# A change to a kernel

A Trainium2 kernel in raw Bass. Each change is traced through the code before it is run; then its result is given, and at the end why.

## The inputs

From the reference program:

~~~python
D_MODEL = 2048
BATCH = 1
SEQ = 512
DEPTH = 2
GRID_W = 64
HEAD_DIM = 128
A_HEADS = 8
A_KV_HEADS = 2
B_HEADS = 4
B_Q_LORA = 512
B_KV_LORA = 256
B_NOPE = 128
B_ROPE = 64
B_V = 128
C_HEADS = 4
WIN_ROWS = 8
WIN_COLS = 16
D_MIX = A_HEADS * HEAD_DIM + B_HEADS * B_V + C_HEADS * HEAD_DIM
Q_BLOCK = 128
ROPE_THETA = 10000.0
NORM_EPS = 1e-6
IN_SPLITS = (
    A_HEADS * HEAD_DIM,
    A_KV_HEADS * HEAD_DIM,
    A_KV_HEADS * HEAD_DIM,
    A_HEADS * HEAD_DIM,
    B_Q_LORA,
    B_KV_LORA,
    B_ROPE,
    B_HEADS * B_V,
    C_HEADS * HEAD_DIM,
    C_HEADS * HEAD_DIM,
    C_HEADS * HEAD_DIM,
    C_HEADS * HEAD_DIM,
)
D_IN = sum(IN_SPLITS)
D_MIX_2 = D_MODEL
EPS = 1e-6
SWA_HEAD_DIM = 64
SWA_HEADS = D_MIX_2 // 2 // SWA_HEAD_DIM
SWA_KV_HEADS = 4
SWA_GROUP = SWA_HEADS // SWA_KV_HEADS
SWA_WIDTH = SWA_HEADS * SWA_HEAD_DIM
SWA_KV_WIDTH = SWA_KV_HEADS * SWA_HEAD_DIM
WINDOW = 128
ROT_DIM = SWA_HEAD_DIM // 4
ROPE_THETA_2 = 500000.0
SG_GROUPS = 8
def setup_inputs(seed=0):
    out = dict(first_inputs(seed))
    for name, value in second_inputs(seed + 1).items():
        if name != "x":
            out[name + "_2"] = value
    return out
def setup_inputs(seed=0):
    import zlib
    import numpy as np
    out = dict(_drawn_inputs(seed))
    spreads = {}
    factors = {'b_mod_2': 4.894,
     'g_post_2': 4.7,
     'swa_sinks_2': 37.338,
     'sg_b_2': 4.845,
     'sg_ln_g_2': 8.0,
     'sg_ln_b_2': 47.18,
     'gla_b_gate_2': 6.691,
     'gla_norm_g_2': 5.774}
    for name, (base, spread) in spreads.items():
        noise = np.random.default_rng([zlib.crc32(name.encode()), seed]).standard_normal(out[name].shape)
        drawn = base * np.exp(spread * noise) if base else spread * noise
        out[name] = __import__('jax').numpy.asarray(drawn.astype(out[name].dtype))
    for name, factor in factors.items():
        out[name] = (out[name] * factor).astype(out[name].dtype)
    return out
~~~

## The kernel

This version passes the check below. Parts that the changes do not touch are left out, as marked.

~~~python
from contextlib import ExitStack
import numpy as np
import concourse.bass as bass
from concourse import mybir
F32 = mybir.dt.float32
F32R = mybir.dt.float32r
I32 = mybir.dt.int32
ALU = mybir.AluOpType
ACT = mybir.ActivationFunctionType
AX = mybir.AxisListType
P = 128
SEQ = 512
TT = SEQ // P
DM = 2048
KC = DM // P
PW = 512
ND = KC // 2
RS, RH = 2, 4
NOUT = DM // PW
NIN, NIN2 = 12, 11
NINS = NIN, NIN2
NP, NP2 = NIN + NOUT, NIN2 + NOUT
# ... lines 23 to 25 left out
B_Q, B_KV, B_NOPE, B_ROPE, B_V = 512, 256, 128, 64, 128
# ... lines 27 to 29 left out
B_CKV_W = B_KV + B_ROPE
# ... lines 31 to 38 left out
MASKED = -1e30
S_H, S_KV, S_D, ROT = 16, 4, 64, 16
S_SC = S_D ** -0.5
# ... lines 42 to 47 stand in the diff
class Count:
    def __init__(self, sem, per, credit=0):
        self.sem, self.per, self.credit = sem, per, credit
        self.made = 0
    def at(self, blk, l, n):
        return l * self.per[blk] + (self.credit + n + (2 * self.per[0] if blk else 0))
# ... lines 54 to 58 left out
def tables():
    t = np.arange(SEQ)
    row, col = t // GRID_W, t % GRID_W
    def axial(width):
        n = width // 2
# ... lines 64 to 71 left out
        return np.ascontiguousarray(out.reshape(2, TT, P, width).transpose(2, 0, 1, 3))
# ... lines 73 to 78 left out
def tables_2():
# ... lines 80 to 89 left out
    for n in range(LEVELS):
        half = CHUNK >> (n + 1)
        m = t // (2 * half) * (2 * half) + half - 1
        sums[:, n, :] = ((u > m) & (u <= t)) | ((u > t) & (u <= m))
        masks[:, n, :] = (u // (2 * half) == t // (2 * half)) & (u // half % 2 == 0) & (t // half % 2 == 1)
# ... lines 95 to 100 left out
def build(nc, io, only_first=False):
    with ExitStack() as ctx:
# ... lines 103 to 106 left out
        sb_at = {}
        def sb(name, shape, dt=F32, at=None):
            size = int(np.prod(shape[1:])) * 4
            offset = place[0] if at is None else at
            t = nc.alloc_sbuf_tensor_at(name, shape, dt, offset=offset, align_bytes=4)
            if at is None:
                sb_at[name] = offset
                place[0] += size
                assert place[0] <= base + arena_bytes, (name, place[0] - base)
            return t
# ... lines 117 to 122 left out
        whi = sb("whi", [P, RH, 2, PW], F32R)
        wlo = sb("wlo", [P, RH, 2, PW], F32R)
        zone_at = place[0]
# ... lines 126 to 132 stand in the diff
        rows = sb("rows", [P, P])
        cols = sb("cols", [P, 96])
        csil = sb("csil", [P, KC])
        ctmp = sb("ctmp", [P, KC])
        ones = sb("ones", [P, 2])
# ... lines 138 to 144 left out
        wmod_at = sb_at["wmod"]
# ... lines 146 to 154 left out
        mv = sb("mv", [P, TT, 2], at=wmod_at + 2304)
        decay = sb("decay", [P, 2, 8], at=wmod_at + 2336)
        es = sb("es", [P, 4], at=wmod_at + 2400)
# ... lines 158 to 163 stand in the diff
            size = int(np.prod(shape))
            names = "abcd"[:len(shape)]
            v = of[:, first:first + size]
            if len(shape) == 1:
                return v
            return v.rearrange(f"p ({' '.join(names)}) -> p {' '.join(names)}",
                               **{n: s for n, s in zip(names, shape)})
        xs = view(0, TT, DM)
# ... lines 172 to 175 left out
        bank = [ctx.enter_context(nc.psum_tensor(f"bank{i}", [P, 512], F32)) for i in range(8)]
        LIN, JOB, OUTB, SCORE, TURN = bank[0:4], bank[0:2], bank[2:4], bank[4:6], bank[6:8]
# ... lines 178 to 180 left out
        MSUM = bank[7]
        rpb_dram = nc.dram_tensor("rpb_pad", (2 * C_H * RPB_R, RPB_P), F32, kind="Internal").ap()
# ... lines 183 to 188 left out
        def count(name, per1, per2=None, credit=0):
            return Count(sem(name), (per1, per1 if per2 is None else per2), credit)
# ... lines 191 to 198 left out
        w_landed = [count(f"w_landed{s}", 16 * NP * ND // RS, 16 * NP2 * ND // RS) for s in range(RS)]
        hi_done = count("hi_done", NP * ND, NP2 * ND)
        lo_done = count("lo_done", NP * ND, NP2 * ND, credit=RS)
        w_used = count("w_used", NP * (ND - 1), NP2 * (ND - 1), credit=RH - 1)
        lin_done = count("lin_done", NP * TT, NP2 * TT, credit=1)
        lin_free = [count(f"lin_free{t}", NP, NP2, credit=1) for t in range(TT)]
        xp_done = count("xp_done", 2 * KC)
        xp_hi = count("xp_hi", 2 * KC)
        xp_free = count("xp_free", 2 * KC, credit=4)
        J1, J2 = 46, 39
        job_done = count("job_done", J1, J2)
        job_ev = count("job_ev", J1, J2, credit=2)
        score_done = count("score_done", UNITS)
        max_done = count("max_done", UNITS)
        exp_done = count("exp_done", UNITS, credit=2)
        turn_done = count("turn_done", UNITS, credit=4)
        pt_done = count("pt_done", UNITS, credit=2)
        pv_done = count("pv_done", UNITS, credit=4)
        fin_done = count("fin_done", UNITS, credit=2)
        sq_done = count("sq_done", TT + TT * NOUT, TT + TT * NOUT)
        tanh_done = count("tanh_done", 16, 16)
        prep = count("prep", 15, 18, credit=TT)
# ... lines 221 to 242 left out
        ajob_ev = count("ajob_ev", 0, 17, credit=2)
# ... lines 244 to 252 left out
        end_in = count("end_in", 16, 16)
        gain_in = count("gain_in", 16, 16 * 3)
        x_saved = count("x_saved", 16 * TT)
# ... lines 256 to 262 stand in the diff
        aside = {}
        def apart(eng):
            if eng not in aside:
                aside[eng] = sem(f"aside{len(aside)}")
            eng.sem_inc(aside[eng], 1)
        block = ctx.enter_context(nc.Block())
        qT_c, kT_c, v_c = view(ZT, C_H, SEQ), view(ZK, C_H, SEQ), view(ZV, TT, PW)
        g_c = view(ZQ, C_H, GM, GRID_W)
        q_a, kv_a = view(ZQ, TT, A_H * HD), view(ZV, TT, 2 * A_KV * HD)
        qT_a, kT_a = view(ZT, 4, SEQ), view(ZK, A_KV, SEQ)
        cq_b, ckv_b = view(ZQ, TT, B_Q), view(ZV, TT, B_CKV_W)
        wuq, wukv = view(PP, 4, 768), view(ZK, 2, 1024)
# ... lines 275 to 294 left out
        BR_C = dict(name="C", first=0, heads=C_H, scores=scores_c, v=lambda h, kt: v_c[:, kt, h * HD:(h + 1) * HD],
                    y=Y_C, j0=1)
        BR_A = dict(name="A", first=16, heads=A_H, scores=scores_a,
                    v=lambda h, kt: kv_a[:, kt, (A_KV + h // 4) * HD:(A_KV + h // 4 + 1) * HD], y=0, j0=9)
        BR_B = dict(name="B", first=48, heads=B_H, scores=scores_b, v=lambda h, kt: v_b[:, kt, h * HD:(h + 1) * HD],
                    y=Y_B, j0=19)
        def turn_job(srcs, width, dst, scale=1.0):
            return ("turn", srcs, width, dst, scale)
# ... lines 303 to 313 left out
        JOBS_B1 = [turn_job([cq_b[:, t, tok(r)] for t in range(TT)], P, cqT[:, r, :], cols[:, B_QC + r:B_QC + r + 1])
# ... lines 315 to 317 left out
                  [turn_job([ckv_b[:, t, B_KV:B_CKV_W] for t in range(TT)], B_ROPE, kpT[0:B_ROPE, :])]
# ... lines 319 to 330 left out
        qT_s, kT_s = view(ZT, 4, SEQ), view(ZK, S_KV, SEQ)
# ... lines 332 to 336 left out
        BR_S = dict(name="S", first=0, heads=S_H, scores=scores_s, y=0, j0=1, blk=1,
# ... lines 338 to 350 left out
        qk_g, vv_g = view(ZV, TT, 2, G_H * G_DK), view(ZK, TT, G_H * G_DV)
# ... lines 352 to 374 left out
        def _(sp):
            def double(blk, l, p, j, w, col, width=PW):
                sp.wait_ge(lo_done.sem, lo_done.at(blk, l, p * ND + j + 1 - RS))
                apart(sp)
# ... lines 379 to 398 stand in the diff
            for t in range(TT):
                sp.dma_start(Y[:, t, :], x_in[:, t, :]).then_inc(boot_x[t], 16)
            sp.wait_ge(boot_pe, 1)
            with sp.Fori(0, 2) as l:
                sp.dma_start(rows[0:KC, :], io["norm_pre"][bass.ds(l, 1), :].rearrange("o (k p) -> (o k) p", p=P))\
                  .then_inc(small_in.sem, 16)
                sp.dma_start(rows[KC:KC + 4, :], io["b_q_norm"][bass.ds(l, 1), :].rearrange("o (k p) -> (o k) p", p=P))\
# ... lines 406 to 412 stand in the diff
                sp.wait_ge(g_built.sem, g_built.at(0, l, 16 * 2 * C_H))
                apart(sp)
# ... lines 415 to 421 stand in the diff
                apart(sp)
                sp.dma_start(view(PP + 3072, 2 * TT * HD), io["rope_a"].rearrange("p a t d -> p (a t d)"))\
                  .then_inc(a_in.sem, 16)
# ... lines 425 to 431 stand in the diff
                apart(sp)
                sp.dma_start(view(PP, 4, 768), io["b_w_uq"][bass.ds(l, 1)].rearrange("o (k p) n -> p (o k) n", p=P))\
                  .then_inc(b_in.sem, 16)
                sp.dma_start(view(ZK, 2, 1024), io["b_w_ukv"][bass.ds(l, 1)].rearrange("o (k p) n -> p (o k) n", p=P))\
# ... lines 436 to 438 left out
                in_panel(l, 10, B_CKV0, B_CKV_W)
                in_panel(l, 11, B_G0)
                out_panel(0, l, NIN, io["w_out"], 0, LEAD)
                sp.wait_ge(fin_done.sem, fin_done.at(0, l, UNITS))
                apart(sp)
                spread(view(ZT, DM), io["norm_post"][bass.ds(l, 1), :], gain_in)
                out_panel(0, l, NIN, io["w_out"], LEAD)
# ... lines 446 to 452 stand in the diff
            sp.wait_ge(mod_added.sem, mod_added.at(0, 2, 0))
            apart(sp)
# ... lines 455 to 460 left out
            def rows_in(first, src):
                n = src.shape[-1] // P
                sp.dma_start(rows[first:first + n, :], src.rearrange("o (k p) -> (o k) p", p=P)).then_inc(small_in.sem, 16)
            with sp.Fori(0, 2) as l:
                one = bass.ds(l, 1)
                sp.wait_ge(job_ev.sem, job_ev.at(1, l, 0))
                apart(sp)
# ... lines 468 to 474 left out
                apart(sp)
# ... lines 476 to 478 left out
                with sp.Fori(0, 3) as p:
                    for j in range(ND):
                        double(1, l, p, j, io["w_in_2"], p * PW)
                with sp.Fori(3, 7) as p:
# ... lines 483 to 487 left out
                apart(sp)
# ... lines 489 to 494 left out
                with sp.Fori(8, 11) as p:
# ... lines 496 to 498 left out
                apart(sp)
                sp.dma_start(gsum, io["gla_sums"]).then_inc(gla_in.sem, 16)
                sp.dma_start(gmasks, io["gla_masks"]).then_inc(gla_in.sem, 16)
                out_panel(1, l, NIN2, io["w_out_2"], 0, LEAD)
                sp.wait_ge(prep.sem, prep.at(1, l, Y_READY + 1))
                apart(sp)
                spread(view(ZT, DM), mod_dram[one, 2 * DM:3 * DM], gain_in)
                spread(view(ZV, DM), io["b_mod_2"][one, 2 * DM:3 * DM], gain_in)
                spread(view(ZK, DM), io["g_post_2"][one, :], gain_in)
                out_panel(1, l, NIN2, io["w_out_2"], LEAD)
                sp.wait_ge(x_saved.sem, x_saved.at(1, l, 16 * TT))
                apart(sp)
                sp.dma_start(xs, x_dram).then_inc(end_in.sem, 16)
                with sp.Fori(NIN2 + 1, NP2) as p:
                    out_panel(1, l, p, io["w_out_2"])
            sp.wait_ge(x_saved.sem, x_saved.at(1, 2, 16 * TT))
            apart(sp)
        @block.tensor
        def _(pe):
            def panel(blk, l, p, width=PW, src=None, n0=0):
                if src is not None:
# ... lines 520 to 525 stand in the diff
                        hi_w, lo_w = whi[:, j % RH, a, 0:width], wlo[:, j % RH, a, 0:width]
                        if src is not None:
                            pe.wait_ge(xp_free.sem, xp_free.at(blk, l, n0 + k + 1))
                            if k + 4 < KC:
                                turns(blk, l, n0, k + 4, src)
                        for t in range(TT):
                            if k == 0:
                                pe.wait_ge(lin_free[t].sem, lin_free[t].at(blk, l, p))
                            out = LIN[t][:, 0:width]
                            hi_x, lo_x = act_hi[:, k, tok(t)], act_lo[:, k, tok(t)]
                            pe.matmul(out, hi_x, lo_w, start=(k == 0), stop=False)
                            pe.matmul(out, hi_x, hi_w, start=False, stop=False)
                            mm = pe.matmul(out, lo_x, hi_w, start=False, stop=(k == KC - 1))
                            if k == KC - 1:
                                mm.then_inc(lin_done.sem, 1)
                    if j < ND - 1:
                        mm.then_inc(w_used.sem, 1)
            def turns(blk, l, n0, k, src):
                if src is xs and k % (KC // 2) == 0:
                    pe.wait_ge(prep.sem, prep.at(blk, l, XS_READY + (2 * k // KC + 1) * TT))
                pe.wait_ge(xp_free.sem, xp_free.at(blk, l, n0 + k + 1 - 4))
                for t in range(TT):
                    tr = pe.transpose(XP[k % 4][:, tok(t)], src[:, t, tok(k)], ident[:, :])
                tr.then_inc(xp_done.sem, 1)
            def job(blk, l, n, jb):
                kind, parts, width, dst, scale = jb
                pe.wait_ge(job_ev.sem, job_ev.at(blk, l, n + 1 - 2))
                apart(pe)
                if kind == "turn":
                    for t, src in enumerate(parts):
                        mm = pe.transpose(JOB[n % 2][0:width, t * src.shape[0]:(t + 1) * src.shape[0]], src,
                                          ident[0:src.shape[0], 0:src.shape[0]])
                else:
                    for r, (lhs, rhs) in enumerate(parts):
                        mm = pe.matmul(JOB[n % 2][0:lhs.shape[-1], 0:width], lhs, rhs, start=(r == 0), stop=(r == len(parts) - 1))
                mm.then_inc(job_done.sem, 1)
            def score(blk, l, br, i):
                u = br["first"] + i
# ... lines 564 to 569 left out
            def turn(blk, l, br, i):
                u = br["first"] + i
# ... lines 572 to 576 left out
            def pv(blk, l, br, i):
                u = br["first"] + i
# ... lines 579 to 585 left out
            def attention(blk, l, br, early=None):
# ... lines 587 to 594 left out
                    if i >= 3:
                        pv(blk, l, br, i - 3)
                pe.wait_ge(fin_done.sem, fin_done.at(blk, l, br["first"] + n))
# ... lines 598 to 607 stand in the diff
            pe.sem_inc(w_used.sem, w_used.credit)
            pe.sem_inc(mod_sum.sem, mod_sum.credit)
            pe.sem_inc(lin_done.sem, lin_done.credit)
            pe.sem_inc(turn_done.sem, turn_done.credit)
            pe.sem_inc(pv_done.sem, pv_done.credit)
# ... lines 613 to 615 left out
            pe.wait_ge(boot_dve, 1)
            with pe.Fori(0, 2) as l:
                pe.wait_ge(small_in.sem, small_in.at(0, l, 48))
# ... lines 619 to 639 stand in the diff
                    job(0, l, j0 + n, jb)
                def next_queries(h):
                    if h + 1 < A_H:
# ... lines 643 to 653 stand in the diff
                    job(0, l, n, jb)
                    n += 1
                pe.wait_ge(b_in.sem, b_in.at(0, l, 48))
# ... lines 657 to 661 left out
                for jb in JOBS_B3:
                    job(0, l, n, jb)
                    n += 1
# ... lines 665 to 673 stand in the diff
                    mm = pe.matmul(OUTB[n % 2][:, c:c + w], lhs, rhs, start=True, stop=True)
                mm.then_inc(ajob_done.sem, 1)
            def decay_sums(l, n, level, pr):
                ajob(l, n, [(gsum[:, level, :], la[:, 2 * pr + i, :], i * 256, 256) for i in range(2)])
            def level_turns(l, g, level, t):
# ... lines 679 to 683 left out
                for w in range(2):
                    for hp in range(2):
                        src = qk_g[:, t, w, tok(hp)] if level == LEVELS else qke[:, s % 2, t % 2, w, tok(hp)]
                        mm = pe.transpose(TURN[g % 2][:, tok(2 * w + hp)], src, ident[:, :])
                mm.then_inc(gt_done.sem, 1)
            def level_scores(l, g):
# ... lines 690 to 694 left out
                for hp in range(2):
                    for e in range(2):
                        half = slice(e * G_DK, (e + 1) * G_DK)
                        mm = pe.matmul(LEVEL[g % 2][e][:, tok(hp)], qkT[half, g % 2, 2 + hp, :], qkT[half, g % 2, hp, :],
                                       start=True, stop=True)
                mm.then_inc(gs_done.sem, 1)
            def gla(l):
# ... lines 702 to 722 left out
                for c in range(7):
                    t, half = c // 2, slice(c % 2 * CHUNK, (c % 2 + 1) * CHUNK)
                    pe.wait_ge(job_ev.sem, job_ev.at(1, l, 32 + c + 1 - 2))
                    apart(pe)
                    for hp in range(2):
                        for e in range(2):
                            h = 2 * hp + e
                            mm = pe.matmul(JOB[c % 2][e * G_DK:(e + 1) * G_DK, tok(hp)],
                                           kt_g[half, t, h * G_DK:(h + 1) * G_DK], vv_g[half, t, tok(h)],
# ... lines 732 to 762 left out
            with pe.Fori(0, 2) as l:
# ... lines 764 to 798 left out
                panel(1, l, NIN2, src=Y, n0=KC)
                apart(pe)
                with pe.Fori(NIN2 + 1, NP2) as p:
                    panel(1, l, p)
        @block.scalar
        def _(act):
            def split_hi(blk, l, p, j, width=PW):
# ... lines 806 to 808 left out
                act.activation(whi[:, j % RH, :, 0:width], stage[:, j % RS, :, 0:width], ACT.Copy)\
                   .then_inc(hi_done.sem, 1)
            def panel(blk, l, p, take, width=PW, after=True, next_width=PW, between=None, turned=None):
                if turned:
                    for k in range(2 * LEAD):
                        turned(k)
                for j in range(LEAD, ND):
                    split_hi(blk, l, p, j, width)
                    if turned:
                        turned(2 * j)
                        turned(2 * j + 1)
                    if between:
                        between(j)
                if after:
                    for j in range(LEAD):
                        split_hi(blk, l, p + 1, j, next_width)
                if take:
                    take(l, p)
            def take_copy(dst, width=PW, blk=0):
                def go(l, p):
                    for t in (0, 2):
                        act.wait_ge(lin_done.sem, lin_done.at(blk, l, p * TT + t + 1))
                        act.activation(dst(t, p), LIN[t][:, 0:width], ACT.Copy).then_inc(lin_free[t].sem, 1)
                return go
            def take_tanh(blk=0):
                def go(l, p):
                    for t in range(TT):
# ... lines 836 to 838 left out
                        act.activation(tanh_tmp[:, t % 2, :], LIN[t][:, :], ACT.Tanh, scale=0.5)\
                           .then_inc(tanh_done.sem, 1)
                return go
            def mod_row_out(l, p):
                act.wait_ge(mod_sum.sem, mod_sum.at(0, l, p + 1))
                act.wait_ge(mod_row.sem, mod_row.at(0, l, 16 * p))
                act.activation(mrow[:, :], MSUM[0:1, :], ACT.Copy).then_inc(mod_ev.sem, 1)
                act.wait_ge(mod_ev.sem, mod_ev.at(0, l, p + 1))
# ... lines 847 to 853 stand in the diff
                    if blk == 0:
                        act.wait_ge(boot_x[t], 16)
                    act.dma_start(x_dram[:, t, :], Y[:, t, :]).then_inc(x_saved.sem, 16)
                    act.activation(xs[:, t, :], Y[:, t, :], ACT.Square, accum_out=ss[:, t:t + 1])\
# ... lines 858 to 871 left out
            def exp(blk, l, br, i):
                u = br["first"] + i
                act.wait_ge(max_done.sem, max_done.at(blk, l, u + 1))
                act.wait_ge(turn_done.sem, turn_done.at(blk, l, u + 1 - 4))
                kw = dict(bias=nmx[:, u % 4, 1:2])
                if br["name"] == "A":
                    kw["scale"] = rsq[:, i % 4, i // 4:i // 4 + 1]
                elif br["name"] != "B":
                    kw["scale"] = -1.0
                w = P * len(tiles_of(br, i))
                act.activation(probs[:, u % 4, 0:w], SCORE[u % 2][:, 0:w], ACT.Exp, accum_out=sm[:, u % 4:u % 4 + 1], **kw)\
# ... lines 883 to 886 left out
            def take_turn(blk, l, br, i):
                u = br["first"] + i
# ... lines 889 to 899 left out
            def out_panel(blk, l, p, after, turned=None):
                panel(blk, l, p, None, after=after, turned=turned)
# ... lines 902 to 908 stand in the diff
            act.sem_inc(ajob_ev.sem, ajob_ev.credit)
            act.sem_inc(mod_row.sem, mod_row.credit)
            act.sem_inc(pt_done.sem, pt_done.credit)
            act.wait_ge(boot_pe, 1)
            act.activation(ctmp[:, :], JOB[0][:, 0:KC], ACT.Tanh, scale=0.5).then_inc(boot_act, 1)
            with act.Fori(0, 2) as l:
# ... lines 915 to 918 left out
                in_panel(l, 0, take_copy(lambda t, p: view(0, TT, PW)[:, t, :]), turned=turned_hi(0, l, 0, cols))
                in_panel(l, 1, take_copy(lambda t, p: view(2048, TT, PW)[:, t, :]))
# ... lines 921 to 930 stand in the diff
                in_panel(l, 10, take_copy(lambda t, p: ckv_b[:, t, :], B_CKV_W), width=B_CKV_W)
# ... lines 932 to 940 stand in the diff
                    if j == 5:
                        act.wait_ge(angles_done.sem, angles_done.at(1, l, 1))
# ... lines 943 to 945 left out
            def gelu_between(l):
                def go(j):
# ... lines 948 to 954 left out
                    if j % 2 == 0:
                        act.activation(gelu_tmp, x.rearrange("p t n -> p (t n)"), ACT.Square).then_inc(gelu_act.sem, 1)
# ... lines 957 to 988 left out
            with act.Fori(0, 2) as l:
# ... lines 990 to 993 left out
                panel(1, l, 0, take_copy(lambda t, p: q_s[:, t, 0:PW], blk=1), turned=turned_mod(l))
                panel(1, l, 1, take_copy(lambda t, p: q_s[:, t, PW:2 * PW], blk=1), between=sines(l))
                panel(1, l, 2, take_copy(lambda t, p: kv_s[:, t, :], blk=1))
                with act.Fori(3, 7) as p:
                    panel(1, l, p, take_tanh(1))
                act.wait_ge(sink_in.sem, sink_in.at(1, l, 16))
                attention(1, l, BR_S)
                with act.Fori(7, 9) as p:
                    panel(1, l, p, take_copy(lambda t, p: zone[:, bass.ds(ZQ + (p - 7) * 2048 + t * PW, PW)], blk=1))
# ... lines 1003 to 1017 left out
        def _(dve):
            def split_lo(blk, l, p, j, width=PW):
# ... lines 1020 to 1023 left out
                dve.tensor_tensor(wlo[:, j % RH, :, 0:width], stage[:, j % RS, :, 0:width],
                                  whi[:, j % RH, :, 0:width].bitcast(F32), ALU.subtract).then_inc(lo_done.sem, 1)
            def panel(blk, l, p, take, width=PW, after=True, next_width=PW, between=None, turned=None):
                if turned:
                    for k in range(2 * LEAD):
                        turned(k)
                for j in range(LEAD, ND):
                    split_lo(blk, l, p, j, width)
                    if turned:
                        turned(2 * j)
                        turned(2 * j + 1)
                    if between:
                        between(j)
                if after:
                    for j in range(LEAD):
                        split_lo(blk, l, p + 1, j, next_width)
                if take:
                    take(l, p)
            def take_copy(dst, width=PW, blk=0):
                def go(l, p):
                    for t in (1, 3):
                        dve.wait_ge(lin_done.sem, lin_done.at(blk, l, p * TT + t + 1))
                        dve.tensor_copy(dst(t, p), LIN[t][:, 0:width]).then_inc(lin_free[t].sem, 1)
# ... lines 1047 to 1055 left out
            def rsqrt(blk, l, n, width):
                v, y, a = (nv[:, i, 0:n] for i in range(3))
                dve.wait_ge(dve_link.sem, dve_link.now(blk, l))
                dve.tensor_scalar(v, ss[:, 0:n], 1.0 / width, EPS, ALU.mult, ALU.add).then_inc(dve_link.next(), 1)
# ... lines 1060 to 1062 left out
                dve.tensor_scalar(y.bitcast(I32), a.bitcast(I32), -1, 0x5F3759DF, ALU.mult, ALU.add).then_inc(dve_link.next(), 1)
                for i in range(3):
# ... lines 1065 to 1070 left out
                    dve.scalar_tensor_tensor(out=out, in0=a, scalar=1.5, in1=y, op0=ALU.add, op1=ALU.mult).then_inc(dve_link.next(), 1)
# ... lines 1072 to 1096 left out
            def take_job(blk, l, n, jb):
                kind, parts, width, dst, scale = jb
                dve.wait_ge(job_done.sem, job_done.at(blk, l, n + 1))
                if kind == "turn":
                    src = JOB[n % 2][0:width, 0:sum(s.shape[0] for s in parts)]
                else:
                    src = JOB[n % 2][:, 0:width]
                if isinstance(scale, float) and scale == 1.0:
                    dve.tensor_copy(dst, src).then_inc(job_ev.sem, 1)
                else:
                    dve.tensor_scalar(dst, src, scale, None, ALU.mult).then_inc(job_ev.sem, 1)
            def row_max(blk, l, br, i):
# ... lines 1109 to 1112 left out
                if br["name"] == "C":
                    bias = g_c[:, h, 6 - 2 * t:14 - 2 * t, :].rearrange("p m k -> p (m k)")
                    apart(dve)
                    dve.tensor_tensor_reduce(s, s, bias, 1.0, 3.0e38, ALU.add, ALU.min, nm).then_inc(max_done.sem, 1)
# ... lines 1117 to 1120 left out
                elif br["name"] == "S":
                    w = P * len(tiles_of(br, i))
                    apart(dve)
                    dve.tensor_tensor_reduce(s[:, 0:w], s[:, 0:w], band[:, 2 * P - w:2 * P], 1.0, sinks[:, h:h + 1],
                                             ALU.add, ALU.min, nm).then_inc(max_done.sem, 1)
                else:
                    dve.tensor_reduce(nm, s, AX.X, ALU.max, negate=True).then_inc(max_done.sem, 1)
            def finish(blk, l, br, i):
# ... lines 1129 to 1132 left out
                if br["name"] == "S":
                    total = den[:, u % 4:u % 4 + 1]
                    dve.tensor_tensor(total, sm[:, u % 4:u % 4 + 1], es[:, u % 4:u % 4 + 1], ALU.add).then_inc(dve_link.next(), 1)
# ... lines 1136 to 1150 left out
            def out_panel(blk, l, p, after, between=None, turned=None):
                panel(blk, l, p, None, after=after, between=between, turned=turned)
                for t in range(TT):
                    dve.wait_ge(sq_done.sem, sq_done.at(blk, l, TT + (p - NINS[blk]) * TT + t + 1))
                    dve.tensor_tensor(Y[:, t, bass.ds((p - NINS[blk]) * PW, PW)], LIN[t][:, :],
                                      zone[:, bass.ds(ZT + (p - NINS[blk]) * PW, PW)], ALU.mult).then_inc(lin_free[t].sem, 1)
            def residual(blk, l):
                dve.tensor_reduce(ss[:, 0:TT], ss[:, TT:TT + TT * NOUT].rearrange("p (t q) -> p t q", t=TT), AX.X, ALU.add).then_inc(dve_link.next(), 1)
                rsqrt(blk, l, TT, DM)
                dve.wait_ge(end_in.sem, end_in.at(blk, l, 16))
                for t in range(TT):
                    dve.scalar_tensor_tensor(out=Y[:, t, :], in0=Y[:, t, :], scalar=rs[:, t:t + 1], in1=xs[:, t, :],
                                             op0=ALU.mult, op1=ALU.add).then_inc(prep.sem, 1)
# ... lines 1164 to 1175 left out
            def a_sums(l, t):
# ... lines 1177 to 1186 left out
                dve.tensor_reduce(ss[:, t * nh:(t + 1) * nh], sq, AX.X, ALU.add).then_inc(dve_link.next(), 1)
# ... lines 1188 to 1223 left out
            def b_between(l):
                junk = view(ZT + 1024, PW)
                def go(j):
                    if j == 2:
                        for t in range(TT):
                            dve.wait_ge(lin_free[t].sem, lin_free[t].at(0, l, 11))
                        for t in range(TT):
                            for x, o in ((cq_b[:, t, :], 0), (ckv_b[:, t, 0:B_KV], TT)):
                                dve.tensor_tensor_reduce(junk[:, 0:x.shape[-1]], x, x, float(B_Q // x.shape[-1]), 0.0,
                                                         ALU.mult, ALU.add, ss[:, o + t:o + t + 1]).then_inc(dve_link.next(), 1)
# ... lines 1234 to 1247 left out
            dve.sem_inc(lo_done.sem, lo_done.credit)
            for c in lin_free:
                dve.sem_inc(c.sem, c.credit)
            for c in (xp_free, job_ev, fin_done, prep):
                dve.sem_inc(c.sem, c.credit)
            dve.wait_ge(boot_act, 1)
            dve.scalar_tensor_tensor(out=csil[:, :], in0=ctmp[:, :], scalar=1.0, in1=JOB[0][:, 0:KC],
                                     op0=ALU.add, op1=ALU.mult).then_inc(boot_dve, 1)
# ... lines 1256 to 1323 left out
            def angles(l):
# ... lines 1325 to 1327 left out
                def go(j):
# ... lines 1329 to 1351 left out
                    dve.tensor_scalar(cosine, prod, -1.0, np.pi / 2, ALU.mult, ALU.add).then_inc(angles_done.sem, 1)
                return go
            def swa_rope(l):
# ... lines 1355 to 1360 left out
                for x, n, o in ((q_s, S_H, 0), (kv_s[:, :, 0:S_KV * S_D], S_KV, 2048)):
# ... lines 1362 to 1371 left out
                    if n == S_H:
                        dve.tensor_tensor(x2, t3, t4, ALU.add).then_inc(dve_link.next(), 1)
                dve.wait_ge(dve_link.sem, dve_link.now(1, l))
                dve.tensor_tensor(x2, t3, t4, ALU.add).then_inc(prep.sem, 1)
            def gelu_between(l):
                def go(j):
# ... lines 1378 to 1384 left out
                    if j % 2 == 0:
                        dve.tensor_scalar(gelu_tmp, gelu_tmp, GELU_A, 1.0, ALU.mult, ALU.add).then_inc(dve_link.next(), 1)
# ... lines 1387 to 1425 left out
            def spatial(l):
# ... lines 1427 to 1432 left out
                for n in range(4):
                    dve.wait_ge(job_done.sem, job_done.at(1, l, 23 + n + 1))
                    for i in range(2):
                        g = 2 * n + i
                        tmp = view(PP + (n % 2) * PW + i * 256, TT, SG_C)
                        src = JOB[(23 + n) % 2][:, i * 256:(i + 1) * 256].rearrange("p (t c) -> p t c", t=TT)
# ... lines 1439 to 1450 left out
            def gla(l):
                dve.wait_ge(job_done.sem, job_done.at(1, l, 28))
                dve.tensor_copy(cgT[0:G_RANK, :], JOB[1][0:G_RANK, :]).then_inc(job_ev.sem, 1)
                for pr in range(2):
                    dve.wait_ge(job_done.sem, job_done.at(1, l, 28 + pr + 1))
                    dve.tensor_tensor(lg[:, pr * 512:(pr + 1) * 512].rearrange("p (t n) -> p t n", t=2),
                                      JOB[pr % 2][:, :].rearrange("p (t n) -> p t n", t=2),
                                      over(gate_b, 2), ALU.add).then_inc(job_ev.sem, 1)
# ... lines 1459 to 1528 left out
                for t in range(TT):
# ... lines 1530 to 1533 left out
                    for e in range(2):
                        half = og[:, t, :, :].rearrange("p (h e) v -> p h e v", e=2)[:, :, e, :]
# ... lines 1536 to 1544 left out
                    dve.tensor_reduce(ss[:, t * G_H:(t + 1) * G_H], osq, AX.X, ALU.add).then_inc(dve_link.next(), 1)
# ... lines 1546 to 1555 left out
            with dve.Fori(0, 2) as l:
# ... lines 1557 to 1560 left out
                dve.tensor_tensor(cols[:, 32:48], cols[:, 32:48], cols[:, 64:80], ALU.add).then_inc(dve_link.next(), 1)
                dve.tensor_tensor(cols[:, 16:32], cols[:, 16:32], cols[:, 48:64], ALU.add).then_inc(dve_link.next(), 1)
                dve.tensor_scalar(bias_c[:, :], cols[:, 80:88], 0.5, None, ALU.mult).then_inc(dve_link.next(), 1)
                dve.wait_ge(dve_link.sem, dve_link.now(1, l))
                dve.scalar_tensor_tensor(out=cols[:, 0:16], in0=cols[:, 32:48], scalar=1.0, in1=cols[:, 0:16],
                                         op0=ALU.add, op1=ALU.mult).then_inc(dve_link.next(), 1)
# ... lines 1567 to 1569 left out
                panel(1, l, 0, take_copy(lambda t, p: q_s[:, t, 0:PW], blk=1), turned=turned_mod(l))
                panel(1, l, 1, take_copy(lambda t, p: q_s[:, t, PW:2 * PW], blk=1), between=angles(l))
                panel(1, l, 2, take_copy(lambda t, p: kv_s[:, t, :], blk=1))
                dve.wait_ge(x_saved.sem, x_saved.at(1, l, 16 * TT))
                panel(1, l, 3, take_gate(lambda p: 0, lambda p: 0, 1), between=lambda j: swa_rope(l) if j == 4 else None)
                with dve.Fori(4, 7) as p:
                    panel(1, l, p, take_gate(lambda p: (p - 3) * PW, lambda p: p - 3, 1))
# ... lines 1577 to 1586 left out
                with dve.Fori(7, 9) as p:
                    panel(1, l, p, take_copy(lambda t, p: zone[:, bass.ds(ZQ + (p - 7) * 2048 + t * PW, PW)], blk=1))
                panel(1, l, 9, take_copy(lambda t, p: view(ZV, TT, PW)[:, t, :], blk=1), between=gelu_between(l))
                panel(1, l, 10, take_copy(lambda t, p: vv_g[:, t, :], blk=1), between=norm_between(l))
# ... lines 1591 to 1595 left out
                def gains(j):
                    if j == ND - 1:
                        g = view(ZT, DM)
                        dve.wait_ge(gain_in.sem, gain_in.at(1, l, 48))
                        dve.tensor_tensor(g, g, view(ZV, DM), ALU.add).then_inc(dve_link.next(), 1)
                        dve.wait_ge(dve_link.sem, dve_link.now(1, l))
                        dve.tensor_tensor(g, g, view(ZK, DM), ALU.mult).then_inc(dve_link.next(), 1)
                        dve.wait_ge(dve_link.sem, dve_link.now(1, l))
                out_panel(1, l, NIN2, True, gains, turned=turned_lo(1, l, KC, 0.5))
                with dve.Fori(NIN2 + 1, NP2 - 1) as p:
                    out_panel(1, l, p, True)
                out_panel(1, l, NP2 - 1, False)
# ... lines 1608 to 1610 left out
        def _(pool):
            pool.sem_inc(mod_used.sem, mod_used.credit)
            pool.memset(ident[:, :], 0.0).then_inc(boot_pool, 1)
            pool.memset(ones[:, :], 1.0).then_inc(boot_pool, 1)
            pool.memset(view(ZV, RPB_P + 1), 0.0).then_inc(boot_pool, 4)
            pool.wait_ge(boot_pool, 6)
            pool.affine_select(out=ident[:, :], in_=ident[:, :], compare_op=ALU.not_equal, fill=1.0,
                               base=0, pattern=[[-1, P]], channel_multiplier=1).then_inc(boot_pool, 1)
# ... lines 1619 to 1625 stand in the diff
                    if k == 0:
                        pool.wait_ge(mod_sum.sem, mod_sum.at(0, l, p))
                    apart(pool)
                    pool.tensor_scalar(mprod[:, :], wmod[:, k % 2, :], csil[:, k:k + 1], 0.0, ALU.mult, ALU.add)\
                        .then_inc(mod_used.sem, 1)
# ... lines 1631 to 1639 stand in the diff
                    for rr in range(2):
                        src = bass.AP(tensor=rpb_dram.tensor,
                                      offset=((l * C_H + h) * RPB_R + 1 - rr) * RPB_P + GRID_W - 1,
                                      ap=[[RPB_P, GM], [-1, GRID_W], [1, GRID_W]])
                        pool.dma_start(g_dram[l, rr * GRID_W:(rr + 1) * GRID_W, h].rearrange("c m k -> m c k"), src)\
                            .then_inc(g_built.sem, 16)
# ... lines 1646 to 1659 stand in the diff
                    if level == 0:
                        continue
                    n = pr * 12 + (level - 1) * 2 + i
# ... lines 1663 to 1666 left out
                    pool.tensor_tensor(acc, acc, stmp[:, g % 2, :, :], ALU.add).then_inc(ga_done.sem, 1)
INPUTS = ["x", "norm_pre", "norm_post", "w_in", "a_q_norm", "a_k_norm", "b_q_norm", "b_kv_norm", "b_w_uq", "b_w_ukv",
          "c_rpb", "w_out", "c_2", "positions_2", "w_mod_2", "b_mod_2", "g_pre_2", "g_post_2", "w_in_2", "w_out_2",
# ... lines 1670 to 1680 left out
    io = {name: nc.dram_tensor(f"in_{name}", a.shape, mybir.dt.from_np(a.dtype), kind="ExternalInput").ap()
          for name, a in arrays.items()}
# ... lines 1683 to 1686 left out
~~~

## The check

Each version is built for the chip and then run in the instruction-level simulator with its race detector on. The run must end, and the outputs must be finite and agree with the reference within bounds. A version can fail by a data race, a semaphore race, a deadlock, NaN or inf, wrong values, a read of memory that it has not written, or a refusal by the build. The simulator fills memory that was never written with NaN and refuses most reads of bytes that still belong to an earlier tile. The race detector takes semaphore waits and drains, with what follows from them, as order. Queue order serves between TensorE's matmuls and transposes, except in the row-tile case below; on another engine it does not order a compute instruction's write after an earlier compute instruction's read, whatever the distance. It also counts as data races, when nothing orders them, two engines on one PSUM bank and 32-partition quadrant, reads included; two matmuls from different row tiles of one tiling mode into one bank and quadrant; and two Pool instructions in which different Q7 cores both read or both write the same 16 partitions, the cores being counted from each operand's start partition. A wait on an engine's compute instruction covers its earlier compute instructions. Most reads of SBUF or PSUM bytes last written under another tensor's name are refused, padding included.

## Change 1, to the kernel above

~~~diff
--- before.py
+++ after.py
@@ -42,6 +42,8 @@
 SG_G, SG_C = 8, 64
 G_H, G_DK, G_DV, G_RANK, CHUNK = 4, 64, 128, 16, 64
 LEVELS = 6
+MOD_STEPS = (2, 2, 2, 1, 2, 2, 2, 1)
+MOD_AT = {2: 0, 3: 1, 4: 2, 5: 3, 7: 4, 8: 5, 9: 6, 10: 7, 11: 8, 13: 9, 14: 10, 15: 11}
 CUM, TAIL = LEVELS, LEVELS + 1
 SU0, CG0, Z0 = 1536, 3584, 3600
 GELU_A, GELU_B = 0.044715, 0.7978845608028654
@@ -126,7 +128,7 @@
         zone = sb("zone", [P, 14336])
         wmod = sb("wmod", [P, 2, PW])
         mprod = sb("mprod", [P, PW])
-        macc = sb("macc", [P, PW])
+        macc = sb("macc", [P, 2, PW])
         mrow = sb("mrow", [1, PW])
         ident = sb("ident", [P, P])
         gmask = sb("gmask", [P, GRID_W])
@@ -158,6 +160,7 @@
         cgw = sb("cgw", [P, KC, G_RANK], at=wmod_at + 2432)
         cgw_hi = sb("cgw_hi", [P, KC, G_RANK], F32R, at=sb_at["mprod"])
         cgw_lo = sb("cgw_lo", [P, KC, G_RANK], F32R, at=sb_at["mprod"] + 4 * KC * G_RANK)
+        junk = sb("junk", [P, PW], at=sb_at["macc"])
         den = sb("den", [P, 4], at=wmod_at + 2416)
         PP, ZQ, ZT, ZK, ZV = 0, 4096, 8192, 10240, 12288
         def view(first, *shape, of=zone):
@@ -256,7 +259,7 @@
         mod_landed = [count(f"mod_landed{s}", 16 * NIN * KC // 2, 0) for s in range(2)]
         mod_used = count("mod_used", NIN * KC, 0, credit=2)
         mod_added = count("mod_added", NIN * KC, 0)
-        mod_sum = count("mod_sum", NIN, 0, credit=1)
+        mod_sum = count("mod_sum", NIN, 0, credit=2)
         mod_ev = count("mod_ev", NIN, 0, credit=1)
         mod_row = count("mod_row", 16 * NIN, 0, credit=1)
         dve_link = count("dve_link", DVE_LINKS1, DVE_LINKS2)
@@ -379,20 +382,24 @@
                 src = w[bass.ds(l, 1), 2 * j * P:(2 * j + 2) * P, bass.ds(col, width)]
                 sp.dma_start(stage[:, j % RS, :, 0:width], src.rearrange("o (a p) n -> p (o a) n", p=P))\
                   .then_inc(w_landed[j % RS].sem, 16)
-            def mod_double(l, p, j):
-                for k in (2 * j, 2 * j + 1):
-                    sp.wait_ge(mod_used.sem, mod_used.at(0, l, p * KC + k + 1 - 2))
+            def mod_tiles(l, p, j):
+                first = p * sum(MOD_STEPS) + sum(MOD_STEPS[0:j])
+                for m in range(first, min(first + MOD_STEPS[j], NIN * KC)):
+                    q, k = m // KC, m % KC
+                    sp.wait_ge(mod_used.sem, mod_used.at(0, l, m + 1 - 2))
                     apart(sp)
-                    src = io["w_mod_2"][bass.ds(l, 1), k * P:(k + 1) * P, bass.ds(p * PW, PW)]
+                    src = io["w_mod_2"][bass.ds(l, 1), k * P:(k + 1) * P, q * PW:(q + 1) * PW]
                     sp.dma_start(wmod[:, k % 2, :], src.rearrange("o p n -> (o p) n"))\
                       .then_inc(mod_landed[k % 2].sem, 16)
             def in_panel(l, p, col, width=PW):
                 for j in range(ND):
                     double(0, l, p, j, io["w_in"], col, width)
-                    mod_double(l, p, j)
+                    mod_tiles(l, p, j)
             def out_panel(blk, l, p, w, first=0, last=ND):
                 for j in range(first, last):
                     double(blk, l, p, j, w, (p - NINS[blk]) * PW)
+                    if blk == 0:
+                        mod_tiles(l, p, j)
             def spread(dst, src, landed):
                 sp.dma_start(dst, src.broadcast_to([P, src.shape[-1]])).then_inc(landed.sem, 16)
             sp.dma_start(rows[0:KC, :], io["c_2"].rearrange("o (k p) -> (o k) p", p=P)).then_inc(boot_dma, 16)
@@ -406,7 +413,7 @@
                   .then_inc(small_in.sem, 16)
                 sp.dma_start(rows[KC + 4:KC + 6, :], io["b_kv_norm"][bass.ds(l, 1), :].rearrange("o (k p) -> (o k) p", p=P))\
                   .then_inc(small_in.sem, 16)
-                with sp.Fori(0, 2) as p:
+                for p in range(2):
                     in_panel(l, p, C_Q0 + p * PW)
                 sp.wait_ge(xp_done.sem, xp_done.at(0, l, KC))
                 apart(sp)
@@ -415,7 +422,7 @@
                 sp.dma_start(gmask[:, :], io["near_mask"]).then_inc(g_in.sem, 16)
                 sp.dma_start(view(ZQ, C_H * GM * GRID_W),
                              g_dram[bass.ds(l, 1)].rearrange("o p h m k -> (o p) (h m k)")).then_inc(g_in.sem, 16)
-                with sp.Fori(2, 4) as p:
+                for p in range(2, 4):
                     in_panel(l, p, C_Q0 + p * PW)
                 in_panel(l, 4, 0)
                 sp.wait_ge(fin_done.sem, fin_done.at(0, l, 16))
@@ -425,7 +432,7 @@
                 for n, name in enumerate(("a_q_norm", "a_k_norm")):
                     src = io[name][bass.ds(l, 1), :]
                     sp.dma_start(view(PP + 2560 + n * HD, HD), src.broadcast_to([P, HD])).then_inc(a_in.sem, 16)
-                with sp.Fori(5, 9) as p:
+                for p in range(5, 9):
                     in_panel(l, p, (p - 4) * PW)
                 in_panel(l, 9, B_CQ0)
                 sp.wait_ge(fin_done.sem, fin_done.at(0, l, 48))
@@ -446,7 +453,7 @@
                 sp.wait_ge(x_saved.sem, x_saved.at(0, l, 16 * TT))
                 apart(sp)
                 sp.dma_start(xs, x_dram).then_inc(end_in.sem, 16)
-                with sp.Fori(NIN + 1, NP) as p:
+                for p in range(NIN + 1, NP):
                     out_panel(0, l, p, io["w_out"])
             sp.wait_ge(mod_row.sem, mod_row.at(0, 2, 0))
             apart(sp)
@@ -520,6 +527,8 @@
                     for k in range(4):
                         turns(blk, l, n0, k, src)
                 for j in range(ND):
+                    if blk == 0 and j == 2 and p in MOD_AT:
+                        mod_row_sum(l, MOD_AT[p])
                     pe.wait_ge(lo_done.sem, lo_done.at(blk, l, p * ND + j + 1))
                     for a in range(2):
                         k = 2 * j + a
@@ -598,10 +607,7 @@
             def mod_row_sum(l, p):
                 pe.wait_ge(mod_added.sem, mod_added.at(0, l, (p + 1) * KC))
                 pe.wait_ge(mod_ev.sem, mod_ev.at(0, l, p))
-                pe.matmul(MSUM[0:1, :], ones[:, 0:1], macc[:, :], start=True, stop=True).then_inc(mod_sum.sem, 1)
-            def in_panel(l, p, width=PW, **kw):
-                panel(0, l, p, width, **kw)
-                mod_row_sum(l, p)
+                pe.matmul(MSUM[0:1, :], ones[:, 0:1], macc[:, p % 2, :], start=True, stop=True).then_inc(mod_sum.sem, 1)
             def banks_free(l, panels, blk=0):
                 for t in range(TT):
                     pe.wait_ge(lin_free[t].sem, lin_free[t].at(blk, l, panels))
@@ -619,21 +625,20 @@
                 pe.wait_ge(lin_free[0].sem, lin_free[0].at(0, l, 0))
                 job(0, l, 0, turn_job([rows[0:KC + 6, :]], P, None))
                 pe.wait_ge(job_ev.sem, job_ev.at(0, l, 1))
-                in_panel(l, 0, src=xs)
-                apart(pe)
-                with pe.Fori(1, 4) as p:
-                    in_panel(l, p)
+                pe.wait_ge(mod_ev.sem, mod_ev.at(0, l, 0))
+                panel(0, l, 0, src=xs)
+                for p in range(1, 4):
+                    panel(0, l, p)
                 banks_free(l, 4)
-                pe.wait_ge(mod_ev.sem, mod_ev.at(0, l, 4))
+                pe.wait_ge(mod_ev.sem, mod_ev.at(0, l, 2))
                 for n, jb in enumerate(JOBS_C):
                     job(0, l, BR_C["j0"] + n, jb)
                 pe.wait_ge(job_ev.sem, job_ev.at(0, l, BR_C["j0"] + 8))
                 attention(0, l, BR_C)
-                apart(pe)
-                with pe.Fori(4, 9) as p:
-                    in_panel(l, p)
+                for p in range(4, 9):
+                    panel(0, l, p)
                 banks_free(l, 9)
-                pe.wait_ge(mod_ev.sem, mod_ev.at(0, l, 9))
+                pe.wait_ge(mod_ev.sem, mod_ev.at(0, l, 6))
                 pe.wait_ge(prep.sem, prep.at(0, l, A_READY + 1))
                 j0 = BR_A["j0"]
                 for n, jb in enumerate(JOBS_AK + JOBS_AQ[0:1]):
@@ -643,11 +648,11 @@
                         job(0, l, j0 + 3 + h, JOBS_AQ[h + 1])
                     pe.wait_ge(job_ev.sem, job_ev.at(0, l, j0 + 3 + h))
                 attention(0, l, BR_A, next_queries)
-                in_panel(l, 9)
-                in_panel(l, 10, B_CKV_W)
-                in_panel(l, 11)
+                panel(0, l, 9)
+                panel(0, l, 10, B_CKV_W)
+                panel(0, l, 11)
                 banks_free(l, NIN)
-                pe.wait_ge(mod_ev.sem, mod_ev.at(0, l, NIN))
+                pe.wait_ge(mod_ev.sem, mod_ev.at(0, l, 9))
                 pe.wait_ge(prep.sem, prep.at(0, l, BTM_READY + 1))
                 n = BR_B["j0"]
                 for jb in JOBS_B1:
@@ -665,9 +670,9 @@
                 pe.wait_ge(job_ev.sem, job_ev.at(0, l, n))
                 attention(0, l, BR_B)
                 panel(0, l, NIN, src=Y, n0=KC)
-                apart(pe)
-                with pe.Fori(NIN + 1, NP) as p:
+                for p in range(NIN + 1, NP):
                     panel(0, l, p)
+            pe.wait_ge(mod_ev.sem, mod_ev.at(0, 2, 0))
             def ajob(l, n, parts):
                 pe.wait_ge(ajob_ev.sem, ajob_ev.at(1, l, n + 1 - 2))
                 for lhs, rhs, c, w in parts:
@@ -847,7 +852,8 @@
                 act.dma_start(mod_dram[bass.ds(l, 1), bass.ds(p * PW, PW)], mrow[:, :]).then_inc(mod_row.sem, 16)
             def in_panel(l, p, take, **kw):
                 panel(0, l, p, take, **kw)
-                mod_row_out(l, p)
+                if p in MOD_AT:
+                    mod_row_out(l, MOD_AT[p])
             def square_sums(blk, l):
                 for t in range(TT):
                     act.wait_ge(prep.sem, prep.at(blk, l, t + 1 - TT))
@@ -902,7 +908,8 @@
                 for t in range(TT):
                     act.wait_ge(sq_done.sem, sq_done.at(blk, l, TT + (p - NINS[blk]) * TT + t - 1))
                     act.wait_ge(lin_done.sem, lin_done.at(blk, l, p * TT + t + 1))
-                    act.activation((mprod, macc)[t % 2][:, :], LIN[t][:, :], ACT.Square,
+                    spare = view(ZK + t % 2 * PW, PW) if blk == 0 else (mprod, junk)[t % 2][:, :]
+                    act.activation(spare, LIN[t][:, :], ACT.Square,
                                    accum_out=ss[:, bass.ds(TT + t * NOUT + p - NINS[blk], 1)]).then_inc(sq_done.sem, 1)
             act.sem_inc(exp_done.sem, exp_done.credit)
             act.sem_inc(mod_ev.sem, mod_ev.credit)
@@ -921,10 +928,10 @@
                 in_panel(l, 2, take_copy(lambda t, p: v_c[:, t, :]))
                 in_panel(l, 3, take_tanh())
                 attention(0, l, BR_C)
-                with act.Fori(4, 6) as p:
+                for p in range(4, 6):
                     in_panel(l, p, take_copy(lambda t, p: zone[:, bass.ds(ZQ + t * 1024 + (p - 4) * PW, PW)]))
                 in_panel(l, 6, take_copy(lambda t, p: kv_a[:, t, :]))
-                with act.Fori(7, 9) as p:
+                for p in range(7, 9):
                     in_panel(l, p, take_tanh())
                 attention(0, l, BR_A)
                 in_panel(l, 9, take_copy(lambda t, p: cq_b[:, t, :]), next_width=B_CKV_W)
@@ -932,9 +939,9 @@
                 in_panel(l, 11, take_tanh())
                 attention(0, l, BR_B)
                 out_panel(0, l, NIN, True, turned=turned_hi(0, l, KC, 0.5))
-                with act.Fori(NIN + 1, NP - 1) as p:
-                    out_panel(0, l, p, True)
-                out_panel(0, l, NP - 1, False)
+                for p in range(NIN + 1, NP):
+                    out_panel(0, l, p, p < NP - 1)
+                    mod_row_out(l, MOD_AT[p])
             act.wait_ge(mod_row.sem, mod_row.at(0, 2, 0))
             def sines(l):
                 def go(j):
@@ -1619,7 +1626,7 @@
             pool.dma_start(rpb_pad[0:2 * C_H * RPB_R, 48:48 + RPB_C],
                            io["c_rpb"].rearrange("l h r c -> (l h r) c")).then_inc(boot_rpb, 16)
             pool.wait_ge(boot_dve, 2)
-            def mod_panel(l, p):
+            def mod_panel(l, p, ring):
                 for k in range(KC):
                     m = p * KC + k
                     pool.wait_ge(mod_landed[k % 2].sem, mod_landed[k % 2].at(0, l, 16 * (p * (KC // 2) + k // 2 + 1)))
@@ -1631,9 +1638,9 @@
                     pool.wait_ge(mod_used.sem, mod_used.at(0, l, m + 1))
                     apart(pool)
                     if k == 0:
-                        pool.tensor_copy(macc[:, :], mprod[:, :]).then_inc(mod_added.sem, 1)
+                        pool.tensor_copy(macc[:, ring, :], mprod[:, :]).then_inc(mod_added.sem, 1)
                     else:
-                        pool.tensor_tensor(macc[:, :], macc[:, :], mprod[:, :], ALU.add).then_inc(mod_added.sem, 1)
+                        pool.tensor_tensor(macc[:, ring, :], macc[:, ring, :], mprod[:, :], ALU.add).then_inc(mod_added.sem, 1)
                     pool.wait_ge(mod_added.sem, mod_added.at(0, l, m + 1))
             def bias_tiles(l):
                 for h in range(C_H):
@@ -1646,14 +1653,16 @@
             for l in range(2):
                 pool.wait_ge(prep.sem, prep.at(0, l, 0))
                 apart(pool)
-                mod_panel(l, 0)
+                mod_panel(l, 0, 0)
                 if l == 0:
                     pool.wait_ge(boot_rpb, 16)
                     pool.dma_start(rpb_dram, rpb_pad[0:2 * C_H * RPB_R, :]).then_inc(boot_rpb, 16)
                     pool.wait_ge(boot_rpb, 32)
                 bias_tiles(l)
-                with pool.Fori(1, NIN) as p:
-                    mod_panel(l, p)
+                mod_panel(l, 1, 1)
+                with pool.Fori(1, NIN // 2) as half:
+                    for ring in range(2):
+                        mod_panel(l, 2 * half + ring, ring)
             with pool.Fori(0, 2) as l:
                 for g in range(4 * (LEVELS + 1)):
                     pr, level, i = g // (2 * LEVELS + 2), g // 2 % (LEVELS + 1), g % 2
~~~

### Trace

1. Hunks in order.
- Constants: adds `MOD_STEPS` (sum 14) and `MOD_AT` (12 panels mapped to rows 0..11).
- SBUF: `macc` goes from [P, PW] to [P, 2, PW] (+2048 B per partition); `junk` is a new name at `sb_at["macc"]`.
- `mod_sum` credit goes from 1 to 2.
- SP: `mod_double` becomes `mod_tiles`, 14 modulation tiles per panel instead of 16, also in block 0's `out_panel`; `Fori` loops become Python loops.
- PE: `mod_row_sum` moves from the end of each input panel to j == 2 of the panels in `MOD_AT`, reading `macc[:, p % 2, :]` into MSUM (bank 7); the `mod_ev` waits get new counts.
- ACT: `mod_row_out` runs only after panels in `MOD_AT`; the Square scratch becomes zone ZK (block 0) or `mprod`/`junk` (block 1); loops are unrolled.
- Pool: `mod_panel` takes `ring`; rows 0 and 1 are straight code, rows 2..11 are in `Fori(1, NIN // 2)`.

2. Tile numbering. `first = p * sum(MOD_STEPS) + sum(MOD_STEPS[0:j])`, cut at NIN*KC = 192. Panel 0 covers tiles 0..13. Panel 1 covers 14, 15 (j=0), 16, 17 (j=1), 18, 19 (j=2), 20 (j=3), and so on. Panel 7 covers 98..111. Panel 13 starts at 182; at j=5 `first` is 191, giving only tile 191. Panels 14 and 15 give empty ranges. All 192 tiles are loaded exactly once. Tile m goes to `wmod` slot k % 2, and `mod_landed` per slot expects 16*(p*8 + k//2 + 1), which agrees with even and odd tiles alternating.

3. Does each row have enough tiles issued before its sum? Before panel p, 14p tiles are due: p=2 gives 28 against 16 for row 0; p=3 gives 42 against 32; p=7 gives 98 against 80; p=13 gives 182 against 160; p=15 gives 192 against 192. As a supply count alone, the table leaves slack. Whether Pool can consume them at that pace is the next question.

4. The Pool gate. The printed lines of `mod_panel` that no hunk touches are `if k == 0:` and `pool.wait_ge(mod_sum.sem, mod_sum.at(0, l, p))`. They lie between the first two Pool hunks, at old lines 1626 and 1627. `at` returns `l * per + credit + n` for block 0, and PE supplies the credit with `pe.sem_inc(mod_sum.sem, mod_sum.credit)`.
- Row 0, l=0: waits for 2; the credit gives 2. Passes.
- Row 1, l=0: waits for 2 + 0 + 1 = 3; the credit gives 2, so one real sum must have been made.
- Row p in general needs p real sums, so row p-1 must already be summed.

5. Does the larger credit loosen this? The credit is added both to the semaphore and inside `at`, so it cancels. Other counters get run-ahead by passing a reduced n, for example `mod_used.at(0, l, m + 1 - 2)` or `job_ev.at(blk, l, n + 1 - 2)`. The wait here still passes n = p. Raising credit from 1 to 2 therefore gives no run-ahead, and the second `macc` half is never filled early. Pool stays blocked at tile 16 until row 0 is summed.

6. Where is row 0 summed? `MOD_AT[2]` is 0, so PE calls `mod_row_sum(l, 0)` at panel 2, j == 2, just before that j's `lo_done` wait. No other call for row 0 is printed after the change. `in_panel` on PE, which summed at the panel's end, is removed. PE must complete all of panel 1 first, since its panels are issued in program order.

7. What does panel 1 need? Its j=3 waits `lo_done.at(0, 0, 12)`. That low part needs the weight pair loaded by SP's `double(0, l, 1, 3, ...)`, issued in SP's order after `mod_tiles(l, 1, 2)`. `mod_tiles(l, 1, 2)` begins with m = 18 and waits `mod_used.at(0, 0, 17)` = 2 + 17 = 19, which is 17 products by Pool.

8. How many products can Pool make? `mod_used` is incremented by the `tensor_scalar` that follows the gate. Row 0 gives 16, so with the credit the semaphore stands at 18. The 17th product is tile 16, the first of row 1, which is behind the wait for 3 on `mod_sum`. SP has issued tiles 16 and 17 (tile 17 waits for 18, which is met), and it stops at tile 18 because 18 < 19.

9. The cycle closes. SP at panel 1, j=2, tile 18 waits for Pool's tile 16. Pool's tile 16 waits for PE's row 0 sum. PE's row 0 sum lies in panel 2, after panel 1's j=3..7. Panel 1's j=3 waits for the weights SP has yet to issue. Could another queue load those weights? `double` is defined under SP, and `in_panel` on SP is the path shown for block 0. Could an engine split j=3 without the load? `split_lo` reads `stage[:, j % RS]`, and `lo_done` has a credit of RS that `at` also adds, so it cancels as above. Could Pool take another route? `bias_tiles(l)` comes before `mod_panel(l, 1, 1)` and supplies no `mod_sum` increment. No schedule escapes.

10. Is anything met before it? Before panels 0 and 1, PE waits `mod_ev.at(0, l, 0)`, which the ACT credit satisfies. ACT skips `mod_row_out` for panels 0 and 1, since neither is in `MOD_AT`. Pool writes only `macc[:, 0, :]`, with a wait on `mod_added` after each add. `mprod` is read by `tensor_copy` after the `mod_used` wait, and is rewritten only after the `mod_added` wait. The second row is never reached, so ring reuse is not exercised.

11. Remaining places, briefly. The unrolled loops pass Python integers to `at` and `bass.ds`. The new scratch at ZK..ZK+1023 in block 0 replaces `mprod`/`macc`, which Pool may be using at that time; whether the last readers of ZK precede it goes through the `panel(0, l, NIN)` waits, partly in lines left out. `junk` is written by Square before use as scratch only. Growth of 2048 B per partition against `arena_bytes` cannot be totalled, since lines of the allocation are left out. The PE operand `macc[:, p % 2, :]` is [128, 512] fp32 and fills one bank, which is legal.

12. Weighing. The fault of steps 4 to 9 is certain on every schedule and is met in panel 1 of the first layer, before any ring, scratch or block 1 change is reached. The forecast is a hang: SP, Pool and PE wait on one another.

Verdict before the run: it deadlocks (chance of passing: 3 in 100).

### Result

The version deadlocked.

~~~text
DeadlockException: Deadlock detected!
simulate(): machine quiescent with 40 timeline(s) still parked — deadlock:
  core 0 I-12502: parked on SemWait { wait: SyncWait { sync_type: semaphore, id: 112, ant_name: Some("w_landed1"), wait_mode: sem_ge_reg, wait_value: None, wait_reg: Some("Activation_tmp_12493") }, receive_overhead_ns: 4 }
  core 0 I-16289: parked on SemWait { wait: SyncWait { sync_type: semaphore, id: 113, ant_name: Some("hi_done"), wait_mode: sem_ge_reg, wait_value: None, wait_reg: Some("DVE_tmp_16286") }, receive_overhead_ns: 11 }
  core 0 I-22065: parked on SemWait { wait: SyncWait { sync_type: semaphore, id: 171, ant_name: Some("mod_sum"), wait_mode: sem_ge_imm, wait_value: Some(3), wait_reg: None }, receive_overhead_ns: 8 }
  core 0 I-391: parked on SemWait { wait: SyncWait { sync_type: semaphore, id: 169, ant_name: Some("mod_used"), wait_mode: sem_ge_reg, wait_value: None, wait_reg: Some("SP_tmp_388") }, receive_overhead_ns: 0 }
  core 0 I-4228: parked on SemWait { wait: SyncWait { sync_type: semaphore, id: 114, ant_name: Some("lo_done"), wait_mode: sem_ge_reg, wait_value: None, wait_reg: Some("PE_tmp_4225") }, receive_overhead_ns: 29 }
[cut]
~~~

## Trying a fix

Steps 4 to 9 found this fault: Pool is parked on `mod_sum` for 3, SP on `mod_used`. The gate must pass `p - 1`. That alone leaves a second cycle: with 14 tiles a panel, tile 98 needs row 6, which needs row 4's sum later in panel 7. Thirteen tiles fit `MOD_AT`.

~~~diff
--- before.py
+++ after.py
@@ -43,5 +43,5 @@
 G_H, G_DK, G_DV, G_RANK, CHUNK = 4, 64, 128, 16, 64
 LEVELS = 6
-MOD_STEPS = (2, 2, 2, 1, 2, 2, 2, 1)
+MOD_STEPS = (2, 2, 2, 1, 2, 2, 1, 1)
 MOD_AT = {2: 0, 3: 1, 4: 2, 5: 3, 7: 4, 8: 5, 9: 6, 10: 7, 11: 8, 13: 9, 14: 10, 15: 11}
 CUM, TAIL = LEVELS, LEVELS + 1
@@ -1632,5 +1632,5 @@
                     pool.wait_ge(mod_landed[k % 2].sem, mod_landed[k % 2].at(0, l, 16 * (p * (KC // 2) + k // 2 + 1)))
                     if k == 0:
-                        pool.wait_ge(mod_sum.sem, mod_sum.at(0, l, p))
+                        pool.wait_ge(mod_sum.sem, mod_sum.at(0, l, p - 1))
                     apart(pool)
                     pool.tensor_scalar(mprod[:, :], wmod[:, k % 2, :], csil[:, k:k + 1], 0.0, ALU.mult, ALU.add)\
~~~

Row p now waits for row p-2, the last reader of its half of `macc`. At 13 tiles a panel, the products that SP needs to reach each sum belong at most to the row after the one summed, and every row's 16 tiles are issued by then; 16 panels offer 208 places for 192 tiles. The risks are the left-out value of `LEAD`, and a race on the new scratch at `ZK` or on `junk`, which the deadlock hid. Chance of passing: 82 in 100.

The patched version passed the check.

The pass confirms both edits together: the `p - 1` gate and 13 tiles a panel let all rows finish, with no race reported on `ZK` or `junk`. Neither edit was run alone, so the second cycle rests on the count, and the patched version was not run on a chip. The patch cures the fault and keeps the deferred sums, the table and both halves of `macc`. It gives up one tile of loading a panel; `LEAD` stayed a left-out value.

## Why change 1 failed

The rule is the code's own semaphore arithmetic. With two halves of `macc`, row p has only to wait for the sum of row p - 2, the last reader of its half.

The second rule ties the loader to the table. To reach the sum of row q at panel p, j == 2, SP must already have loaded that panel's j = 1, so the tiles before it may need products of row q + 1 at most.

The passing kernel had the same wait. It was safe because each panel loaded its own row's 16 tiles and PE summed at the panel's end. A chip would hang as well.

The trace in hindsight. Two clauses are false, without effect on the verdict. Step 4 gives `if k == 0:` and the `mod_sum` wait as the printed lines of `mod_panel` that no hunk touches, but `apart(pool)` and the `tensor_scalar` after them are printed and untouched too. Step 11 says that the operand `macc[:, p % 2, :]` fills one bank, but `macc` lies in SBUF. It is the output `MSUM[0:1, :]`, 512 fp32 wide, that fills a bank's width in one partition.

Steps 4 to 9 decided the case, and their counts hold. Step 3's supply counts are right, but the look at Pool's pace that it announced ended at row 1, so the table's later cycle at row 6 went unnoticed; the same count finds another at row 11, first needed in panel 12, while row 9 is summed in panel 13.

Step 11 left the `ZK` scratch and the SBUF total on left-out lines. The failing run was built and simulated, so space is settled. The patched version keeps that scratch unchanged, and its pass shows no race there that the check can find.

To carry over. When sums are deferred to a later panel and the accumulator becomes a two-slot ring, lower the producer's wait count by the ring depth minus one, here `p` to `p - 1` (a larger credit alone cancels in `at`), then trace the loader's order for every row of the new table.
